# Source tidy-up of the two-layer hybrid kernel: unused names, the SBUF reservation, the semaphore declarations and long lines

A Trainium2 kernel in raw Bass, reviewed for correctness before it was run.

## The reference

~~~python
import math
import jax, jax.numpy as jnp
from jax import lax
import numpy as np
D_MODEL = 1024
BATCH = 1
SEQ = 512
DEPTH = 2
CHUNK = 64
LEFT_CHUNKS = 8
BAND_CHUNKS = LEFT_CHUNKS + 1
BAND_LEN = BAND_CHUNKS * CHUNK
HEAD_DIM = 64
MIX_A_WIDTH = D_MODEL // 2
MIX_B_WIDTH = D_MODEL - MIX_A_WIDTH
A_HEADS = MIX_A_WIDTH // HEAD_DIM
MAX_REL = 2 * CHUNK
SSM_GROUP = 16
SSM_GROUPS = MIX_B_WIDTH // SSM_GROUP
SSM_STATE = 64
DT_MIN = 1e-3
DT_MAX = 1e-1
C_WIDTH = D_MODEL
C_HEADS = C_WIDTH // HEAD_DIM
SB_BLOCK = 128
D_FF = -(-8 * D_MODEL // (3 * 256)) * 256
DEEPNORM_ALPHA = (2 * DEPTH) ** 0.25
DEEPNORM_BETA = (8 * DEPTH) ** -0.25
LN_EPS = 1e-5
N_EVEN = (DEPTH + 1) // 2
N_ODD = DEPTH // 2
EVEN_IN = 3 * MIX_A_WIDTH + MIX_B_WIDTH
ODD_IN = 3 * C_WIDTH
kernel_name = "hybrid_chunkattn_s5_stickbreak_deepnorm"
def layer_norm(x, g, b):
    xf = x.astype(jnp.float32)
    mu = jnp.mean(xf, axis=-1, keepdims=True)
    var = jnp.mean(jnp.square(xf - mu), axis=-1, keepdims=True)
    y = (xf - mu) * lax.rsqrt(var + LN_EPS) * g.astype(jnp.float32) + b.astype(jnp.float32)
    return y.astype(x.dtype)
def chunk_band_attention(q, k, v, rel_table):
    b_, s_, _ = q.shape
    n_chunks = s_ // CHUNK
    def heads(t):
        return t.reshape(b_, n_chunks, CHUNK, A_HEADS, HEAD_DIM).transpose(0, 3, 1, 2, 4)
    band = jnp.arange(n_chunks)[:, None] + jnp.arange(BAND_CHUNKS)[None, :]
    valid = jnp.repeat(band >= LEFT_CHUNKS, CHUNK, axis=1)
    q_pos = LEFT_CHUNKS * CHUNK + jnp.arange(CHUNK)
    k_pos = jnp.arange(BAND_LEN)
    rel = jnp.clip(q_pos[:, None] - k_pos[None, :], -MAX_REL, MAX_REL) + MAX_REL
    bias = rel_table[:, rel].astype(jnp.float32)
    scale = HEAD_DIM ** -0.5
    pad = ((0, 0), (LEFT_CHUNKS, 0), (0, 0), (0, 0))
    def one_sequence(args):
        qh, kh, vh = args
        kb = jnp.pad(kh, pad)[:, band].reshape(A_HEADS, n_chunks, BAND_LEN, HEAD_DIM)
        vb = jnp.pad(vh, pad)[:, band].reshape(A_HEADS, n_chunks, BAND_LEN, HEAD_DIM)
        s = jnp.einsum('hcqd,hckd->hcqk', qh, kb).astype(jnp.float32) * scale + bias[:, None]
        s = jnp.where(valid[None, :, None, :], s, -1e30)
        p = jax.nn.softmax(s, axis=-1)
        return jnp.einsum('hcqk,hckd->hcqd', p.astype(vb.dtype), vb)
    o = lax.map(one_sequence, (heads(q), heads(k), heads(v)))
    return o.transpose(0, 2, 3, 1, 4).reshape(b_, s_, MIX_A_WIDTH)
def _complex_affine_combine(e1, e2):
    a1r, a1i, b1r, b1i = e1
    a2r, a2i, b2r, b2i = e2
    ar = a2r * a1r - a2i * a1i
    ai = a2r * a1i + a2i * a1r
    br = a2r * b1r - a2i * b1i + b2r
    bi = a2r * b1i + a2i * b1r + b2i
    return (ar, ai, br, bi)
def s5_mixer(u, lam_re, lam_im, b_re, b_im, c_re, c_im, d_skip, log_dt, glu_w, glu_b):
    b_, s_, _ = u.shape
    f32 = jnp.float32
    ug = u.reshape(b_, s_, SSM_GROUPS, SSM_GROUP).astype(f32)
    dt = jnp.exp(log_dt.astype(f32))[:, None]
    lr = lam_re.astype(f32)
    li = lam_im.astype(f32)
    mag = jnp.exp(lr * dt)
    ar = mag * jnp.cos(li * dt)
    ai = mag * jnp.sin(li * dt)
    den = lr * lr + li * li
    fr = ((ar - 1.0) * lr + ai * li) / den
    fi = (ai * lr - (ar - 1.0) * li) / den
    br_, bi_ = b_re.astype(f32), b_im.astype(f32)
    bbar_r = fr[..., None] * br_ - fi[..., None] * bi_
    bbar_i = fr[..., None] * bi_ + fi[..., None] * br_
    bu_r = jnp.einsum('bsgi,gpi->sbgp', ug, bbar_r)
    bu_i = jnp.einsum('bsgi,gpi->sbgp', ug, bbar_i)
    a_r = jnp.broadcast_to(ar[None, None], (s_, 1, SSM_GROUPS, SSM_STATE))
    a_i = jnp.broadcast_to(ai[None, None], (s_, 1, SSM_GROUPS, SSM_STATE))
    _, _, x_r, x_i = lax.associative_scan(_complex_affine_combine, (a_r, a_i, bu_r, bu_i), axis=0)
    y = (jnp.einsum('sbgp,gip->bsgi', x_r, c_re.astype(f32))
         - jnp.einsum('sbgp,gip->bsgi', x_i, c_im.astype(f32))
         + d_skip.astype(f32) * ug)
    y = jax.nn.gelu(y).reshape(b_, s_, MIX_B_WIDTH)
    y = y * jax.nn.sigmoid(y @ glu_w.astype(f32) + glu_b.astype(f32))
    return y.astype(u.dtype)
def stick_breaking_attention(q, k, v):
    b_, s_, _ = q.shape
    def heads(t):
        return t.reshape(b_, s_, C_HEADS, HEAD_DIM).transpose(0, 2, 1, 3)
    qh, kh, vh = heads(q), heads(k), heads(v)
    scale = HEAD_DIM ** -0.5
    outs = []
    for blk in range(s_ // SB_BLOCK):
        t0 = blk * SB_BLOCK
        end = t0 + SB_BLOCK
        qb = qh[:, :, t0:end]
        kp = kh[:, :, :end]
        vp = vh[:, :, :end]
        z = jnp.einsum('bhqd,bhkd->bhqk', qb, kp).astype(jnp.float32) * scale
        t_idx = t0 + jnp.arange(SB_BLOCK)
        s_idx = jnp.arange(end)
        strict = s_idx[None, :] < t_idx[:, None]
        log_keep = jnp.where(strict, jax.nn.log_sigmoid(-z), 0.0)
        rev = lax.cumsum(log_keep, axis=3, reverse=True)
        after = jnp.concatenate([rev[..., 1:], jnp.zeros_like(rev[..., :1])], axis=-1)
        w = jnp.where(strict, jnp.exp(jax.nn.log_sigmoid(z) + after), 0.0)
        outs.append(jnp.einsum('bhqk,bhkd->bhqd', w.astype(vp.dtype), vp))
    o = jnp.concatenate(outs, axis=2)
    return o.transpose(0, 2, 1, 3).reshape(b_, s_, C_WIDTH)
def swiglu(x, w1, w3, w2):
    return (jax.nn.silu(x @ w1) * (x @ w3)) @ w2
def setup_inputs(seed: int = 0) -> dict:
    key = jax.random.key(seed)
    ks = jax.random.split(key, 24)
    f32 = jnp.float32
    nrm = lambda k, shape, s: jax.random.normal(k, shape, f32) * s
    x = jax.random.normal(ks[0], (BATCH, SEQ, D_MODEL), f32)
    even_w_in = nrm(ks[1], (N_EVEN, D_MODEL, EVEN_IN), D_MODEL ** -0.5)
    even_rel_bias = nrm(ks[2], (N_EVEN, A_HEADS, 2 * MAX_REL + 1), 0.1)
    n_idx = jnp.arange(SSM_STATE, dtype=f32)
    ssm_lambda_re = -0.5 + nrm(ks[3], (N_EVEN, SSM_GROUPS, SSM_STATE), 0.01)
    ssm_lambda_im = jnp.broadcast_to(math.pi * n_idx, (N_EVEN, SSM_GROUPS, SSM_STATE)).astype(f32)
    b_scale = (2 * SSM_GROUP) ** -0.5
    ssm_b_re = nrm(ks[4], (N_EVEN, SSM_GROUPS, SSM_STATE, SSM_GROUP), b_scale)
    ssm_b_im = nrm(ks[5], (N_EVEN, SSM_GROUPS, SSM_STATE, SSM_GROUP), b_scale)
    c_scale = (2 * SSM_STATE) ** -0.5
    ssm_c_re = nrm(ks[6], (N_EVEN, SSM_GROUPS, SSM_GROUP, SSM_STATE), c_scale)
    ssm_c_im = nrm(ks[7], (N_EVEN, SSM_GROUPS, SSM_GROUP, SSM_STATE), c_scale)
    ssm_d = nrm(ks[8], (N_EVEN, SSM_GROUPS, SSM_GROUP), 1.0)
    ssm_log_dt = jax.random.uniform(ks[9], (N_EVEN, SSM_GROUPS), f32, math.log(DT_MIN), math.log(DT_MAX))
    ssm_glu_w = nrm(ks[10], (N_EVEN, MIX_B_WIDTH, MIX_B_WIDTH), MIX_B_WIDTH ** -0.5)
    ssm_glu_b = nrm(ks[11], (N_EVEN, MIX_B_WIDTH), 0.01)
    even_w_out = nrm(ks[12], (N_EVEN, D_MODEL, D_MODEL), DEEPNORM_BETA * D_MODEL ** -0.5)
    odd_w_in = nrm(ks[13], (N_ODD, D_MODEL, ODD_IN), D_MODEL ** -0.5)
    odd_w_out = nrm(ks[14], (N_ODD, C_WIDTH, D_MODEL), DEEPNORM_BETA * C_WIDTH ** -0.5)
    ffn_w1 = nrm(ks[15], (DEPTH, D_MODEL, D_FF), D_MODEL ** -0.5)
    ffn_w3 = nrm(ks[16], (DEPTH, D_MODEL, D_FF), D_MODEL ** -0.5)
    ffn_w2 = nrm(ks[17], (DEPTH, D_FF, D_MODEL), DEEPNORM_BETA * D_FF ** -0.5)
    ln_mix_g = 1.0 + nrm(ks[18], (DEPTH, D_MODEL), 0.01)
    ln_mix_b = nrm(ks[19], (DEPTH, D_MODEL), 0.01)
    ln_ffn_g = 1.0 + nrm(ks[20], (DEPTH, D_MODEL), 0.01)
    ln_ffn_b = nrm(ks[21], (DEPTH, D_MODEL), 0.01)
    return {"x": x, "even_w_in": even_w_in, "even_rel_bias": even_rel_bias,
            "ssm_lambda_re": ssm_lambda_re, "ssm_lambda_im": ssm_lambda_im,
            "ssm_b_re": ssm_b_re, "ssm_b_im": ssm_b_im, "ssm_c_re": ssm_c_re, "ssm_c_im": ssm_c_im,
            "ssm_d": ssm_d, "ssm_log_dt": ssm_log_dt, "ssm_glu_w": ssm_glu_w, "ssm_glu_b": ssm_glu_b,
            "even_w_out": even_w_out, "odd_w_in": odd_w_in, "odd_w_out": odd_w_out,
            "ffn_w1": ffn_w1, "ffn_w3": ffn_w3, "ffn_w2": ffn_w2,
            "ln_mix_g": ln_mix_g, "ln_mix_b": ln_mix_b, "ln_ffn_g": ln_ffn_g, "ln_ffn_b": ln_ffn_b}
def reference(x, even_w_in, even_rel_bias, ssm_lambda_re, ssm_lambda_im, ssm_b_re, ssm_b_im,
              ssm_c_re, ssm_c_im, ssm_d, ssm_log_dt, ssm_glu_w, ssm_glu_b, even_w_out,
              odd_w_in, odd_w_out, ffn_w1, ffn_w3, ffn_w2, ln_mix_g, ln_mix_b, ln_ffn_g, ln_ffn_b):
    h = x
    for layer in range(DEPTH):
        if layer % 2 == 0:
            e = layer // 2
            proj = h @ even_w_in[e]
            qa, ka, va, ub = jnp.split(proj, [MIX_A_WIDTH, 2 * MIX_A_WIDTH, 3 * MIX_A_WIDTH], axis=-1)
            oa = chunk_band_attention(qa, ka, va, even_rel_bias[e])
            ob = s5_mixer(ub, ssm_lambda_re[e], ssm_lambda_im[e], ssm_b_re[e], ssm_b_im[e],
                          ssm_c_re[e], ssm_c_im[e], ssm_d[e], ssm_log_dt[e], ssm_glu_w[e], ssm_glu_b[e])
            mix = jnp.concatenate([oa, ob], axis=-1) @ even_w_out[e]
        else:
            o = layer // 2
            qc, kc, vc = jnp.split(h @ odd_w_in[o], 3, axis=-1)
            mix = stick_breaking_attention(qc, kc, vc) @ odd_w_out[o]
        h = layer_norm(DEEPNORM_ALPHA * h + mix, ln_mix_g[layer], ln_mix_b[layer])
        ffn = swiglu(h, ffn_w1[layer], ffn_w3[layer], ffn_w2[layer])
        h = layer_norm(DEEPNORM_ALPHA * h + ffn, ln_ffn_g[layer], ln_ffn_b[layer])
    return h
_drawn_inputs = setup_inputs
def setup_inputs(seed=0):
    import zlib
    import numpy as np
    out = dict(_drawn_inputs(seed))
    spreads = {}
    factors = {'even_rel_bias': 8.0,
     'ssm_lambda_re': 64.0,
     'ssm_lambda_im': 64.0,
     'ssm_b_re': 64.0,
     'ssm_b_im': 64.0,
     'ssm_c_re': 64.0,
     'ssm_c_im': 64.0,
     'ssm_log_dt': 64.0,
     'ssm_glu_b': 64.0,
     'ln_mix_g': 3.944,
     'ln_mix_b': 3.942,
     'ln_ffn_g': 11.864,
     'ln_ffn_b': 11.313}
    for name, (base, spread) in spreads.items():
        noise = np.random.default_rng([zlib.crc32(name.encode()), seed]).standard_normal(out[name].shape)
        drawn = base * np.exp(spread * noise) if base else spread * noise
        out[name] = __import__('jax').numpy.asarray(drawn.astype(out[name].dtype))
    for name, factor in factors.items():
        out[name] = (out[name] * factor).astype(out[name].dtype)
    return out
~~~

## The kernel before

This version passed the check below.

Parts that the change does not touch are left out, as marked.

~~~python
import math
from contextlib import ExitStack
import numpy as np
import concourse.bass as bass
from concourse import mybir
P = 128
D = 1024
S = 512
KT = D // P
NT = S // P
DFF = 2816
FT = DFF // P
WA = 512
AT = WA // P
HD = 64
A_HEADS = WA // HD
C_HEADS = D // HD
CHUNK = 64
MAX_REL = 2 * CHUNK
NREL = 2 * MAX_REL + 1
G, GI, PS = 32, 16, 64
PAIRS = G // 2
GQ = G // AT
PQ = PAIRS // AT
L = P // GI
NC = S // L
ALPHA = 4.0 ** 0.25
EPS = 1e-5
QSCALE = HD ** -0.5
MASKED = -1e30
WB = 1024
RAW = 3
WS = 5
TAIL = 4
ALU = mybir.AluOpType
ACT = mybir.ActivationFunctionType
F32 = mybir.dt.float32
F32R = mybir.dt.float32r
AX = mybir.AxisListType
TWO_PI_1 = 6.28125
TWO_PI_2 = math.floor((2 * math.pi - TWO_PI_1) * 2 ** 20) / 2 ** 20
TWO_PI_3 = float(np.float32(2 * math.pi - TWO_PI_1 - TWO_PI_2))
ROUNDER = 1.5 * 2.0 ** 23
PI_BELOW = 3.1415925
TRI = {0: 0, 1: 512, 3: 896, 2: 1024}
TRI_W = 1280
def build(nc, x, even_w_in, rel, lam_re, lam_im, b_re, b_im, c_re, c_im, d_skip, log_dt, glu_w, glu_b,
          even_w_out, odd_w_in, odd_w_out, w1, w3, w2, ln_mix_g, ln_mix_b, ln_ffn_g, ln_ffn_b, out):
    blocks = []
    def feature_tile(w, c0):
        blocks.append(w[:, c0:c0 + P].rearrange("(k p) n -> p k n", p=P))
    def row_tiles(w, r0, c0, cols):
        n = WB // cols
        blocks.append(w[r0:r0 + n * P, c0:c0 + cols].rearrange("(k p) n -> p k n", p=P))
    ewi, ewo = even_w_in[0], even_w_out[0]
    owi, owo = odd_w_in[0], odd_w_out[0]
    for m in range(AT):
        feature_tile(ewi, 3 * WA + m * P)
    for b in range(4):
        row_tiles(ewi, b * 2 * P, 2 * WA, WA)
# ... lines 61 to 63 left out
    GLU = len(blocks)
    for b in range(2):
        blocks.append(glu_w[0][:, b * 256:(b + 1) * 256].rearrange("(k p) n -> p k n", p=P))
    EOUT = len(blocks)
    for k in range(KT):
        row_tiles(ewo, k * P, 0, D)
    FFN = [len(blocks), 0]
    def ffn_blocks(layer):
        FFN[layer] = len(blocks)
        for m in range(FT):
            feature_tile(w1[layer], m * P)
            feature_tile(w3[layer], m * P)
        for k in range(FT):
            row_tiles(w2[layer], k * P, 0, D)
    ffn_blocks(0)
    OV = len(blocks)
    for k in range(KT):
        row_tiles(owi, k * P, 2 * D, D)
    OQK = len(blocks)
    for m in range(KT):
        feature_tile(owi, m * P)
        feature_tile(owi, D + m * P)
    OOUT = len(blocks)
    for k in range(KT):
        row_tiles(owo, k * P, 0, D)
    ffn_blocks(1)
    NBLK = len(blocks)
    ctx = ExitStack()
    with ctx:
        base = 16512
        fence = ctx.enter_context(nc.sbuf_tensor("fence", [P, (229344 - base) // 4], F32))
        at = [base]
        def put(name, shape, dt=F32, off=None):
            o = at[0] if off is None else off
            t = nc.alloc_sbuf_tensor_at(name, shape, dt, offset=o)
            size = (4 * int(np.prod(shape[1:])) + 31) // 32 * 32
            if off is None:
                at[0] += size
            return t, o + size
        def fixed(name, shape, dt=F32):
            return put(name, shape, dt)[0]
        raw = fixed("raw", [P, RAW, WB])
        whi = fixed("whi", [P, WS, WB], F32R)
        wlo = fixed("wlo", [P, WS, WB], F32R)
        xhi = fixed("xhi", [P, KT, S], F32R)
        xlo = fixed("xlo", [P, KT, S], F32R)
        arena = at[0]
        h = fixed("h", [P, NT, D])
        g_region = at[0]
        ghi = fixed("ghi", [P, FT, S], F32R)
        glo = fixed("glo", [P, FT, S], F32R)
        lnp = fixed("lnp", [P, 2, D])
        arena_end = at[0]
        ident = fixed("ident", [P, P])
        tri = fixed("tri", [P, P], F32R)
        ones = fixed("ones", [P, P], F32R)
        sg = fixed("sg", [P, 2, S])
        gt = fixed("gt", [P, 2, S])
        stats = fixed("stats", [P, NT, 2, 6])
        mv = fixed("mv", [P, NT, 2])
        lns = fixed("lns", [P, NT, 4])
        glub = fixed("glub", [P, AT])
        sm = fixed("sm", [P, 3, 4])
        assert at[0] <= 229344
        e = [arena]
        def even(name, shape, dt=F32):
            t, e[0] = put(name, shape, dt, e[0])
            assert e[0] <= arena_end, (name, e[0] - arena_end)
            return t
        pt = even("pt", [P, NT, S])
        bias = even("bias", [P, 2, S])
        gk = even("gk", [2 * GI, PQ, L, GI])
        zin_r = even("zin_r", [P, PQ, NC])
        zin_i = even("zin_i", [P, PQ, NC])
        assert e[0] == g_region
        qT = even("qT", [P, AT, S])
        kT = even("kT", [P, AT, S])
        v = even("v", [P, NT, WA])
        sc = even("sc", [P, 3, S])
        yT = even("yT", [P, AT, L, NC])
        phr = even("phr", [P, PAIRS, NC])
        phi = even("phi", [P, PAIRS, NC])
        u8 = even("u8", [P, AT, GQ, NC])
        kept, _ = put("kept", [P, 2, S], F32, e[0])
        uP = even("uP", [P, L, NC])
        bnr = even("bnr", [P, PAIRS, GI])
# ... lines 150 to 194 left out
        ps = ctx.enter_context(nc.psum_tensor("ps", [P, 8, S], F32))
        psf = ps[:].rearrange("p b n -> p (b n)")
        u_dram = nc.dram_tensor("u_scratch", (AT, P, S), F32, kind="Internal").ap()
        y_dram = nc.dram_tensor("y_scratch", (AT, P, S), F32, kind="Internal").ap()
        rel_dram = nc.dram_tensor("rel_scratch", (A_HEADS, 5 * P), F32, kind="Internal").ap()
        def sem(name):
            return ctx.enter_context(nc.semaphore(name))
# ... lines 202 to 215 left out
        y_landed = [sem(f"y_landed{i}") for i in range(AT)]
        toep_landed = sem("toep_landed")
        wn_ready, cx_ready, gk_ready, xs_ready = (
            sem(n) for n in ("wn_ready", "cx_ready", "gk_ready", "xs_ready"))
        ssm_done = sem("ssm_done")
        ssm_out = [sem(f"ssm_out{i}") for i in range(2)]
        tables_ready, pool_self = sem("tables_ready"), sem("pool_self")
        bd_ready = sem("bd_ready")
        relext_ready, rel_stored = sem("relext_ready"), sem("rel_stored")
        bias_landed = [sem(f"bias_landed{i}") for i in range(2)]
        s_done, s_biased, s_negmax, s_exp, p_ready, pt_done, pt_out, pv_done, ao_hi, ao_out = (
            sem(n) for n in ("s_done", "s_biased", "s_negmax", "s_exp", "p_ready", "pt_done", "pt_out",
                             "pv_done", "ao_hi", "ao_out"))
        ao_kept = sem("ao_kept")
        y_gelu, y_hi, y_ready, glu_done, glu_sig, ob_ready, ob_hi, mix_b = (
            sem(n) for n in ("y_gelu", "y_hi", "y_ready", "glu_done", "glu_sig", "ob_ready", "ob_hi", "mix_b"))
        acc_done, var_ready, std_ready, rstd_ready, scaled, h_ready, h_last, lnp_landed, h_landed = (
            sem(n) for n in ("acc_done", "var_ready", "std_ready", "rstd_ready", "scaled", "h_ready", "h_last",
                             "lnp_landed", "h_landed"))
        silu_ready, g_ready, g_hi, g_lo = (sem(n) for n in ("silu_ready", "g_ready", "g_hi", "g_lo"))
        ov_out, qk_hi, qk_out = sem("ov_out"), sem("qk_hi"), sem("qk_out")
        z_done, l_ready, z_read, sp_raw, sp_masked, sp_hi, sp_lo, r_done, lw_ready, w_exp, w_ready, opv_done, o_out = (
            sem(n) for n in ("z_done", "l_ready", "z_read", "sp_raw", "sp_masked", "sp_hi", "sp_lo", "r_done", "lw_ready",
                             "w_exp", "w_ready", "opv_done", "o_out"))
        omix_hi, omix = sem("omix_hi"), sem("omix")
        early_done, early_added = sem("early_done"), sem("early_added")
        dve_self, act_self = sem("dve_self"), sem("act_self")
        out_stored = sem("out_stored")
        ITEMS = [(hd, i) for hd in range(A_HEADS) for i in range(NT)]
        TICKS = len(ITEMS) + NT - 1
        STEPS = 5
        TOEP = 16 * L * 2
        PERIOD = 7
        SSM_BANK = (7, 5)
        def ssm_steps(n):
            after = [(n // PERIOD - 1, 4)] if n % PERIOD == 0 else []
            now = [(n // PERIOD, n % PERIOD)] if n % PERIOD < 4 else []
            return [(q, st) for q, st in after + now if 0 <= q < AT]
        def ssm_read(q, st):
            k = STEPS * q + st
            return ssm_out[k % 2], k // 2 + 1
        X_USED = 24
        def qk_of(n):
            return n // 4 + 2 if n % 4 == 3 and n // 4 + 2 < 2 * AT else None
        EARLY_K = KT // 2
        def mixed_behind(hd):
            return {C_HEADS - 4: range(EARLY_K), C_HEADS - 3: (4, 5), C_HEADS - 1: (6,)}.get(hd, ())
        EARLY = [(t, half) for t in range(NT) for half in range(2)]
        LEAD = 3
        def qk_bank(n):
            return 7 if n == 1 else 6
        block = ctx.enter_context(nc.Block())
        @block.sync
        def _(sp_):
# ... lines 270 to 278 left out
                    eng.dma_start(dst, src).then_inc(w_landed[b % RAW], 16)
                    issued[0] += 1
            xt = x[0].rearrange("(t p) d -> t p d", p=P)
            eng.dma_start(pl[:, 7, :], lam_re[0].rearrange("(a b) p -> a (b p)", b=2)).then_inc(lam_landed, 16)
            eng.dma_start(pl[:, 8, :], lam_im[0].rearrange("(a b) p -> a (b p)", b=2)).then_inc(lam_landed, 16)
            eng.dma_start(dt2[:], log_dt[0].rearrange("(a b) -> a b", b=2)).then_inc(lam_landed, 16)
            eng.dma_start(h[:, 0, :], xt[0]).then_inc(x_landed[0], 16)
            weights_upto(1)
            for t in range(1, NT):
                eng.dma_start(h[:, t, :], xt[t]).then_inc(x_landed[t], 16)
            weights_upto(2)
            eng.dma_start(bnr[:], b_re[0].rearrange("(a b) p i -> (b p) a i", b=2)).then_inc(b_landed, 16)
            eng.dma_start(bni[:], b_im[0].rearrange("(a b) p i -> (b p) a i", b=2)).then_inc(b_landed, 16)
            for dst, src in ((cdr, c_re), (cdi, c_im)):
                for dup in range(2):
                    eng.dma_start(dst[:, :, dup, :], src[0].rearrange("(t g) j p -> (g j) t p", g=GQ)).then_inc(
                        c_landed, 16)
            eng.dma_start(reltab[:], rel[0]).then_inc(rel_landed, 16)
            for b in range(2):
                eng.dma_start(dd[b * GI:(b + 1) * GI], d_skip[0].rearrange("(a b) j -> b a j", b=2)[b]
                              .partition_broadcast(GI)).then_inc(d_landed, 16)
            eng.dma_start(glub[:], glu_b[0].rearrange("(t p) -> p t", p=P), allow_slow_non_contiguous=True).then_inc(glub_landed, 16)
            weights_upto(5)
            for q in range(AT):
                weights_upto(q + 7)
                sp_.wait_ge(proj_out, q + 1)
                eng.dma_start(u_dram[q], uP[:].rearrange("p s c -> p (s c)")).then_inc(u_stored, 16)
                sp_.wait_ge(u_stored, 16 * (q + 1))
                src = u_dram[q].rearrange("(g i) (s c) -> s i g c", g=GQ, s=L)
                for s in range(L):
                    r = L - 1 - s
                    eng.dma_start(u8[GI * r:GI * (r + 1), q], src[s]).then_inc(u_landed[q], 16)
            def load_bias(hd):
                if hd >= 2:
                    sp_.wait_ge(s_biased, NT * (hd - 1))
                src = bass.AP(rel_dram.tensor, hd * 5 * P, [[1, P], [1, S]])
                eng.dma_start(bias[:, hd % 2, :], src).then_inc(bias_landed[hd % 2], 16)
            def ssm_moves(steps):
                for q, s in steps:
                    if s == 3:
                        sp_.wait_ge(gk_ready, q + 1)
                        if q:
                            sp_.wait_ge(ssm_done, STEPS * q)
# ... lines 322 to 376 left out
        def _(pool):
# ... lines 378 to 392 left out
            def lower_upto(n):
                while split[0] < min(n, NBLK):
                    b = split[0]
                    pool.wait_ge(w_hi, b + 1)
                    eng.tensor_tensor(wlo[:, b % WS, :], raw[:, b % RAW, :], whi[:, b % WS, :].bitcast(F32),
                                      ALU.subtract).then_inc(w_lo, 1)
                    split[0] += 1
            def mask(t, signal):
                for j in range(NT):
                    o = TRI[j]
                    eng.affine_select(out=t[:, o:o + P], in_=t[:, o:o + P], compare_op=ALU.is_gt, fill=0.0,
                                      base=0, pattern=[[1, P]], channel_multiplier=-1).then_inc(signal, 1)
            own = [0]
            def link(ins):
                own[0] += 1
                ins.then_inc(pool_self, 1)
                pool.wait_ge(pool_self, own[0])
            def sum_of_products(o_, a, b, c, d, op, signal, value):
                n = int(np.prod(o_.shape[1:]))
                t0, t1 = (gt[:, k, 0:n].rearrange("p (a b c) -> p a b c", b=o_.shape[2], c=GI) for k in range(2))
                eng.tensor_tensor(t0, a, b, ALU.mult).then_inc(pool_self, 1)
                own[0] += 1
                link(eng.tensor_tensor(t1, c, d, ALU.mult))
                eng.tensor_tensor(o_, t0, t1, op).then_inc(signal, 1)
                pool.wait_ge(signal, value)
            def build_in(q):
# ... lines 419 to 467 left out
            for hd in range(C_HEADS + 1):
                if hd < C_HEADS:
                    pool.wait_ge(sp_raw, hd + 1)
                    mask(sp, sp_masked)
                if hd:
                    pool.wait_ge(w_exp, hd)
                    mask(wt[:, (hd - 1) % 3], w_ready)
                lower_upto(min(OQK + LEAD + WS + hd, OOUT + WS))
# ... lines 476 to 478 left out
        def _(act):
# ... lines 480 to 508 left out
            eng.activation(pl[:, 5, :], pl[:, 13, :], ACT.Sin).then_inc(trig_ready, 1)
            def project_out(n, dst, scale=None):
                act.wait_ge(w_used, (n if n < AT else n + 4) + 1)
                src = ps[:, 4 + n % 2 if n < AT else 6 if n == AT + 1 else 4, :]
# ... lines 513 to 568 left out
            def pair_keep(j):
                act.wait_ge(pv_done, 2 * j + 2)
                if j == 0:
                    act.wait_ge(u_stored, 16 * AT)
                    act.wait_ge(bd_ready, 4)
                eng.copy(kept[:, j, :], ps[:, 6, :]).then_inc(ao_kept, 1)
            def pair_upper(j):
                if j < 2:
# ... lines 577 to 579 left out
                act.wait_ge(w_used, GLU)
                eng.copy(xhi[:, j, :], kept[:, j, :] if j < 2 else ps[:, 6, :]).then_inc(ao_hi, 1)
            act.wait_ge(tables_ready, 1)
            act.wait_ge(const_ready, 7)
# ... lines 584 to 588 left out
            for n in range(TICKS):
# ... lines 590 to 610 left out
                if n in (26, 34):
                    pair_upper((n - 10) // 8)
            act.wait_ge(glub_landed, 16)
            for m in range(AT):
                if m % 2:
# ... lines 616 to 620 left out
                eng.activation(sg[:, m % 2, :], ps[:, 4 + m % 2, :], ACT.Sigmoid,
                               bias=glub[:, m:m + 1]).then_inc(glu_sig, 1)
                act.wait_ge(ob_ready, m + 1)
                eng.copy(xhi[:, AT + m, :].rearrange("p (c t) -> p c t", t=L),
                         gt[:, m % 2, :].rearrange("p (t c) -> p c t", t=L)).then_inc(ob_hi, 1)
            def norm(n, f):
# ... lines 627 to 638 left out
                if n < 3:
                    upper_upto(f + 4)
                    upper_x(n + 1, 2)
                    upper_x(n + 1, 3)
            def product(first, nk):
                for k in range(nk):
                    upper_upto(first + k)
# ... lines 646 to 669 left out
            def stick_logs(hd):
                act.wait_ge(z_done, hd + 1)
                if hd:
                    act.wait_ge(z_read, hd)
                link(eng.activation(lg[:], psf[:, 0:TRI_W], ACT.Abs))
                link(eng.activation(lg[:], lg[:], ACT.Exp, scale=-1.0))
                eng.activation(lg[:], lg[:], ACT.Ln, bias=1.0).then_inc(l_ready, 1)
            def stick_upper(hd):
                act.wait_ge(sp_masked, NT * (hd + 1))
                if hd:
                    act.wait_ge(r_done, hd)
                eng.copy(sphi[:], sp[:]).then_inc(sp_hi, 1)
            def stick_exp(hd):
                act.wait_ge(lw_ready, hd + 1)
                eng.activation(wt[:, hd % 3], wt[:, hd % 3], ACT.Exp).then_inc(w_exp, 1)
            def oqk_outs(n):
                act.wait_ge(w_used, OQK + n + 1)
                if n >= 4 and n % 2 == 0:
                    act.wait_ge(z_done, n - 2)
                hi = oqk_hi[:, n // 2 % 2, n % 2, :]
                if n % 2 == 0:
                    eng.mul(hi, ps[:, qk_bank(n), :], QSCALE).then_inc(qk_hi, 1)
                else:
                    eng.copy(hi, ps[:, qk_bank(n), :]).then_inc(qk_hi, 1)
            def pair_out(j):
                act.wait_ge(opv_done, 2 * j + 2)
                eng.copy(oatt[:, j, :], ps[:, 7, :]).then_inc(o_out, 1)
            def mix_upper(j):
                act.wait_ge(o_out, j + 1)
                act.wait_ge(w_used, OOUT)
                eng.copy(xhi[:, j, :], oatt[:, j, :]).then_inc(omix_hi, 1)
            eng.preload_act_table_set("natural_log_exp_and_others")
            for n in range(LEAD):
# ... lines 703 to 730 left out
        def _(dve):
# ... lines 732 to 738 left out
            def link(ins):
                count(ins)
                settle()
            def tt(o_, a, b, op):
                return eng.tensor_tensor(o_, a, b, op)
            def lower_x(n, t):
                dve.wait_ge(x_hi, NT * n + t + 1)
                cols = slice(t * P, (t + 1) * P)
                tt(xlo[:, :, cols], psf[:, 2 * t * S:2 * (t + 1) * S].rearrange("p (k n) -> p k n", k=KT),
                   xhi[:, :, cols].bitcast(F32), ALU.subtract).then_inc(x_ready, 1)
            def products4(a_r, a_i, b_r, b_i, n, shape):
                v4 = [t[:, 0:n] if len(shape) == 1 else
# ... lines 751 to 778 left out
            link(tt(q_(RC), q_(RC), q_(RS), ALU.min))
            eng.tensor_scalar(q_(RC), q_(RC), math.pi / 2, None, ALU.add).then_inc(arg_ready, 1)
            for t in range(NT):
                lower_x(0, t)
# ... lines 783 to 812 left out
                            ).then_inc(relext_ready, 1)
            dve.wait_ge(d_landed, 32)
            dve.wait_ge(const_ready, 7)
            link(tt(eye2[:], ident[0:2 * GI, 0:GI], ident[0:2 * GI, GI:2 * GI], ALU.add))
            link(tt(dd[:], dd[:], eye2[:].unsqueeze(1).broadcast_to((2 * GI, PAIRS, GI)), ALU.mult))
            dve.wait_ge(pl_turned, 1)
            eng.tensor_copy(par[:].rearrange("p a b -> p (a b)"), ps[:, 6, 0:7 * PAIRS]).then_inc(par_read, 1)
            dve.wait_ge(par_read, 1)
            dve.wait_ge(c_turned, 1)
            cre = ps[:, 7, :].rearrange("p (a b j) -> p a b j", b=2, j=GI)
            cim = ps[:, 0, :].rearrange("p (a b j) -> p a b j", b=2, j=GI)
            for b in range(2):
                rows = slice(b * PS, (b + 1) * PS)
                count(eng.tensor_copy(cr[rows], cre[rows, :, b, :]))
                count(eng.tensor_scalar(nci[rows], cim[rows, :, b, :], -1.0, None, ALU.mult))
            settle()
            eng.engine_nop().then_inc(par_out, 1)
            def wide(i, n):
                return par[:, i, :].unsqueeze(2).broadcast_to((P, PAIRS, n))
            dve.wait_ge(b_landed, 32)
            cmul(bbr[:], bbi[:], bnr[:], bni[:], wide(FR, GI), wide(FI, GI), PAIRS * GI, (PAIRS, GI))
            pr, pi, npi = pw[:, 0], pw[:, 1], pw[:, 2]
            count(eng.memset(pw[:, 0, :, 0:1], 1.0))
            count(eng.memset(pw[:, 1, :, 0:1], 0.0))
            count(eng.tensor_copy(pw[:, 0:2, :, 1], par[:, 0:2, :]))
            settle()
            n = 1
            while n < L:
                by_r = pw[:, 0, :, n:n + 1].broadcast_to((P, PAIRS, n))
                by_i = pw[:, 1, :, n:n + 1].broadcast_to((P, PAIRS, n))
                cmul(pw[:, 0, :, n + 1:2 * n + 1], pw[:, 1, :, n + 1:2 * n + 1], pw[:, 0, :, 1:n + 1],
                     pw[:, 1, :, 1:n + 1], by_r, by_i, PAIRS * n, (PAIRS, n))
                n *= 2
            link(eng.tensor_scalar(pw[:, 2], pw[:, 1], -1.0, None, ALU.mult))
            eng.engine_nop().then_inc(tables_ready, 1)
            a = (par[:, CS, :], par[:, SN, :])
            for k in range(int(math.log2(L))):
                b = (ph[:, k % 2, 0, :], ph[:, k % 2, 1, :])
                cmul(*b, *a, *a, PAIRS, (PAIRS,))
                a = b
            count(eng.memset(phr[:, :, 0:1], 1.0))
            count(eng.memset(phi[:, :, 0:1], 0.0))
            count(eng.tensor_copy(phr[:, :, 1], a[0]))
# ... lines 856 to 869 left out
            def rotate(q, part):
# ... lines 871 to 875 left out
                if part == 0:
# ... lines 877 to 882 left out
                    count(tt(zin_r[:], v4[0], v4[1], ALU.add))
                    tt(zin_i[:], v4[3], v4[2], ALU.subtract).then_inc(ssm_out[k % 2], 1)
                if part == 1:
                    dve.wait_ge(*ssm_read(q, 2))
# ... lines 887 to 889 left out
                if part == 2:
                    settle()
                    v4 = products4(zr[:], zi[:], fr_, fi_, PQ * NC, (PQ, NC))
                    for b in range(2):
                        rows = slice(b * PS, (b + 1) * PS)
                        tt(xsr[rows, :, b, 1:], v4[0][rows], v4[1][rows], ALU.subtract).then_inc(xs_ready, 1)
                        tt(xsi[rows, :, b, 1:], v4[2][rows], v4[3][rows], ALU.add).then_inc(xs_ready, 1)
            def ssm_vector(n):
# ... lines 898 to 911 left out
            def biased(n):
                hd, i = ITEMS[n]
                w = (i + 1) * P
                if i == 0:
                    dve.wait_ge(bias_landed[hd % 2], 16 * (hd // 2 + 1))
                    link(eng.memset(bias[P - CHUNK:P, hd % 2, S - CHUNK:S], MASKED))
                dve.wait_ge(s_done, n + 1)
                if n >= 3:
                    dve.wait_ge(pt_done, n - 2)
                eng.tensor_tensor_reduce(sc[:, n % 3, 0:w], ps[:, n % 2, 0:w], bias[:, hd % 2, S - w:S], 1.0, -3e38,
                                         ALU.add, ALU.max, sm[:, n % 3, 0:1]).then_inc(s_biased, 1)
                dve.wait_ge(s_biased, n + 1)
                eng.tensor_scalar(sm[:, n % 3, 1:2], sm[:, n % 3, 0:1], -1.0, None, ALU.mult).then_inc(s_negmax, 1)
            def normalised(n):
                w = (ITEMS[n][1] + 1) * P
                dve.wait_ge(s_exp, n + 1)
                link(eng.reciprocal(sm[:, n % 3, 3:4], sm[:, n % 3, 2:3]))
                eng.tensor_scalar(sc[:, n % 3, 0:w], sc[:, n % 3, 0:w], sm[:, n % 3, 3:4], None,
                                  ALU.mult).then_inc(p_ready, 1)
            def pair_lower(j):
                dve.wait_ge(ao_hi, j + 1)
                tt(xlo[:, j, :], kept[:, j, :] if j < 2 else ps[:, 6, :], xhi[:, j, :].bitcast(F32), ALU.subtract).then_inc(ao_out, 1)
            for n in range(TICKS):
                if n < len(ITEMS):
                    biased(n)
                if 0 <= n - 1 < len(ITEMS):
                    normalised(n - 1)
                ssm_vector(n)
                if X_USED < n <= X_USED + 3:
                    pair_lower(n - X_USED - 1)
            for q in range(AT):
                dve.wait_ge(y_hi, q + 1)
                tt(ylo[:, q, :], yT[:, q].rearrange("p t c -> p (t c)"), yhi[:, q, :].bitcast(F32),
                   ALU.subtract).then_inc(y_ready, 1)
            pair_lower(A_HEADS // 2 - 1)
            for m in range(AT):
                dve.wait_ge(glu_sig, m + 1)
                tt(gt[:, m % 2, :], yT[:, m].rearrange("p t c -> p (t c)"), sg[:, m % 2, :],
                   ALU.mult).then_inc(ob_ready, 1)
                dve.wait_ge(ob_hi, m + 1)
                tt(xlo[:, AT + m, :].rearrange("p (c t) -> p c t", t=L),
                   gt[:, m % 2, :].rearrange("p (t c) -> p c t", t=L),
                   xhi[:, AT + m, :].rearrange("p (c t) -> p c t", t=L).bitcast(F32), ALU.subtract).then_inc(mix_b, 1)
            def norm(n):
                dve.wait_ge(lnp_landed, 32 * (n + 1))
                def statistics(t):
# ... lines 958 to 966 left out
                    link(eng.bn_aggr(mv[:, t, :], stats[:, t].rearrange("p a b -> p (a b)")))
                    eng.tensor_scalar(lns[:, t, 0:1], mv[:, t, 1:2], EPS, None, ALU.add).then_inc(var_ready, 1)
                def centre(t):
                    link(eng.scalar_tensor_tensor(out=h[:, t, :], in0=h[:, t, :], scalar=mv[:, t, 0:1],
# ... lines 971 to 986 left out
            def ffn(layer):
                for m in range(FT):
# ... lines 989 to 994 left out
                    dve.wait_ge(g_hi, c + 1)
                    tt(glo[:, m, :], gt[:, m % 2, :], ghi[:, m, :].bitcast(F32), ALU.subtract).then_inc(g_lo, 1)
            dve.wait_ge(h_landed, 16 * NT)
            norm(0)
            ffn(0)
            norm(1)
            def stick_plus(hd):
                dve.wait_ge(l_ready, hd + 1)
                if hd:
                    dve.wait_ge(sp_lo, hd)
                eng.scalar_tensor_tensor(out=sp[:], in0=psf[:, 0:TRI_W], scalar=0.0, in1=lg[:], op0=ALU.max,
                                         op1=ALU.add).then_inc(sp_raw, 1)
                if hd >= 3:
                    dve.wait_ge(opv_done, hd - 2)
                eng.scalar_tensor_tensor(out=wt[:, hd % 3], in0=psf[:, 0:TRI_W], scalar=0.0, in1=lg[:],
                                         op0=ALU.min, op1=ALU.subtract).then_inc(z_read, 1)
            def stick_lower(hd):
                dve.wait_ge(sp_hi, hd + 1)
                tt(splo[:], sp[:], sphi[:].bitcast(F32), ALU.subtract).then_inc(sp_lo, 1)
            def stick_weight(hd):
                dve.wait_ge(r_done, hd + 1)
                dve.wait_ge(z_read, hd + 1)
                tt(wt[:, hd % 3], wt[:, hd % 3], psf[:, 3 * S:3 * S + TRI_W], ALU.subtract).then_inc(lw_ready, 1)
            def qk_lower(n):
                dve.wait_ge(qk_hi, n + 1)
                hi = oqk_hi[:, n // 2 % 2, n % 2, :].bitcast(F32)
                lo = oqk_lo[:, n // 2 % 2, n % 2, :]
                eng.scalar_tensor_tensor(out=lo, in0=ps[:, qk_bank(n), :], scalar=QSCALE if n % 2 == 0 else 1.0, in1=hi,
                                         op0=ALU.mult, op1=ALU.subtract).then_inc(qk_out, 1)
            for n in range(LEAD):
                qk_lower(n)
# ... lines 1026 to 1028 left out
            def mix_lower(j):
                dve.wait_ge(omix_hi, j + 1)
                tt(xlo[:, j, :], oatt[:, j, :], xhi[:, j, :].bitcast(F32), ALU.subtract).then_inc(omix, 1)
            def early_add(i):
                t, half = EARLY[i]
# ... lines 1034 to 1048 left out
                    stick_lower(hd + 1)
                if hd + 1 + LEAD < 2 * KT:
                    qk_lower(hd + 1 + LEAD)
                if hd == C_HEADS - 2:
                    early_add(2)
                for j in mixed_behind(hd):
                    mix_lower(j)
            for i in range(3, len(EARLY)):
                early_add(i)
            mix_lower(KT - 1)
            dve.wait_ge(early_added, len(EARLY))
            norm(2)
            ffn(1)
            norm(3)
        @block.tensor
        def _(pe):
            eng = nc.tensor
            def three(o_, w_hi_, w_lo_, x_hi_, x_lo_, start, stop):
                eng.matmul(o_, w_hi_, x_hi_, start=start, stop=False)
                eng.matmul(o_, w_hi_, x_lo_, start=False, stop=False)
                return eng.matmul(o_, w_lo_, x_hi_, start=False, stop=stop)
            def feature_major(b, o_, hi, lo, nk=KT, col=0, cols=P, ready=None):
                pe.wait_ge(w_lo, b + 1)
                wh = whi[:, b % WS, :].rearrange("p (k n) -> p k n", k=nk)
                wl = wlo[:, b % WS, :].rearrange("p (k n) -> p k n", k=nk)
                c = slice(col, col + P)
                for k in range(nk):
                    if ready:
                        ready(k)
                    mm = three(o_, wh[:, k, c], wl[:, k, c], hi[:, k, :], lo[:, k, :], k == 0, k == nk - 1)
                return mm
            def token_rows(b, k, r, width, hi, lo, t, bank, n_half, start, stop):
                c = slice(t * P, (t + 1) * P)
                for half in range(n_half):
                    w = slice(r * width + half * S, r * width + half * S + S)
                    o_ = ps[:, bank + half, :]
                    eng.matmul(o_, hi[:, k, c], whi[:, b % WS, w], start=start, stop=False)
                    eng.matmul(o_, hi[:, k, c], wlo[:, b % WS, w], start=False, stop=False)
                    mm = eng.matmul(o_, lo[:, k, c], whi[:, b % WS, w], start=False, stop=stop)
                return mm
            def turn(n, t):
                for k in range(KT):
                    mm = eng.transpose(psf[:, 2 * t * S + k * P:2 * t * S + (k + 1) * P],
                                       h[:, t, k * P:(k + 1) * P], ident[:])
                mm.then_inc(turned, 1)
            def turn_normed(n, t):
# ... lines 1095 to 1098 left out
                turn(n, t)
            def token_major(first, nk, hi, lo, norm_n, ready=None, order=(0, 1, 2, 3), before=None, k0=0):
                for k in range(k0, nk - TAIL):
                    pe.wait_ge(w_lo, first + k + 1)
# ... lines 1103 to 1220 left out
            def scores(n):
# ... lines 1222 to 1227 left out
                eng.matmul(ps[:, n % 2, 0:(i + 1) * P], qT[rows, hd // 2, i * P:(i + 1) * P],
                           kT[rows, hd // 2, 0:(i + 1) * P], start=True, stop=True).then_inc(s_done, 1)
            def turn_probs(n):
                hd, i = ITEMS[n]
# ... lines 1232 to 1237 left out
            def head_out(hd):
# ... lines 1239 to 1242 left out
                if hd == 6:
                    pe.wait_ge(ao_out, hd // 2)
                for j in range(NT):
                    mm = eng.matmul(ps[rows, 6, j * P:S], v[:, j, hd * HD:(hd + 1) * HD], pt[:, j, j * P:S],
# ... lines 1247 to 1260 left out
            for m in range(AT):
# ... lines 1262 to 1266 left out
                mm.then_inc(w_used if m % 2 else glu_done, 1)
            pe.wait_ge(ao_out, A_HEADS // 2)
            def mix_ready(k):
                if k >= AT:
# ... lines 1271 to 1284 left out
            def ffn(layer):
# ... lines 1286 to 1301 left out
                for m in range(2, FT):
                    c = layer * FT + m
                    for part in range(2):
# ... lines 1305 to 1308 left out
                        mm.then_inc(w_used, 1)
                def ready(k):
                    pe.wait_ge(g_lo, layer * FT + k + 1)
                def before(t):
# ... lines 1313 to 1337 left out
            def stick_scores(hd):
# ... lines 1339 to 1341 left out
                if hd:
                    pe.wait_ge(z_read, hd)
                for j in range(NT):
                    keys, queries = slice(j * P, (j + 1) * P), slice(j * P, S)
                    mm = three(psf[:, TRI[j]:TRI[j] + (NT - j) * P],
                               oqk_hi[rows, j_ % 2, 1, keys], oqk_lo[rows, j_ % 2, 1, keys],
                               oqk_hi[rows, j_ % 2, 0, queries], oqk_lo[rows, j_ % 2, 0, queries], True, True)
                mm.then_inc(z_done, 1)
            def stick_sums(hd):
                pe.wait_ge(sp_lo, hd + 1)
                if hd:
                    pe.wait_ge(lw_ready, hd)
                for j in range(NT):
                    for j2 in range(j, NT):
# ... lines 1356 to 1359 left out
                        mm = eng.matmul(o_, w[:], splo[:, cols], start=False, stop=(j2 == NT - 1))
                mm.then_inc(r_done, 1)
            def stick_out(hd):
                rows = slice((hd % 2) * HD, (hd % 2 + 1) * HD)
                pe.wait_ge(w_ready, NT * (hd + 1))
                if hd >= 2 and hd % 2 == 0:
                    pe.wait_ge(o_out, hd // 2)
                for j in range(NT):
                    mm = eng.matmul(ps[rows, 7, j * P:S], ov[:, j, hd * HD:(hd + 1) * HD],
                                    wt[:, hd % 3, TRI[j]:TRI[j] + (NT - j) * P], start=(j == 0), stop=(j == NT - 1))
                mm.then_inc(opv_done, 1)
            def early_part(i):
                t, half = EARLY[i]
# ... lines 1373 to 1415 left out
            def banks_read(t):
                if t == 0:
                    pe.wait_ge(lw_ready, C_HEADS)
                if t == NT - 1:
                    pe.wait_ge(early_added, len(EARLY))
            token_major(OOUT, KT, xhi, xlo, 2, omix_ready, before=banks_read, k0=EARLY_K)
            ffn(1)
_INS = ["x", "even_w_in", "even_rel_bias", "ssm_lambda_re", "ssm_lambda_im", "ssm_b_re", "ssm_b_im", "ssm_c_re",
        "ssm_c_im", "ssm_d", "ssm_log_dt", "ssm_glu_w", "ssm_glu_b", "even_w_out", "odd_w_in", "odd_w_out",
        "ffn_w1", "ffn_w3", "ffn_w2", "ln_mix_g", "ln_mix_b", "ln_ffn_g", "ln_ffn_b"]
def kernel(**inputs):
# ... lines 1427 to 1430 left out
    for name in _INS:
        a = np.ascontiguousarray(inputs[name])
        arrays[f"in_{name}"] = a
        args.append(nc.dram_tensor(f"in_{name}", a.shape, mybir.dt.from_np(a.dtype), kind="ExternalInput").ap())
    out = nc.dram_tensor("out", (1, S, D), F32, kind="ExternalOutput").ap()
# ... lines 1436 to 1439 left out
~~~

## The change

The change cleans up the source of a kernel that already works, and the emitted instruction streams are meant to stay as they were. It drops an unused enum alias, three unused views of the power table and an unused parameter of `feature_major`. It gives the SBUF upper limit one name, `top`, which both the reservation and its assertion use, and renames the reserving tensor `whole_sbuf`. The long semaphore declaration becomes two, and a few over-long lines are wrapped.

~~~diff
--- before.py
+++ after.py
@@ -35,9 +35,8 @@
 ALU = mybir.AluOpType
 ACT = mybir.ActivationFunctionType
 F32 = mybir.dt.float32
 F32R = mybir.dt.float32r
-AX = mybir.AxisListType
 TWO_PI_1 = 6.28125
 TWO_PI_2 = math.floor((2 * math.pi - TWO_PI_1) * 2 ** 20) / 2 ** 20
 TWO_PI_3 = float(np.float32(2 * math.pi - TWO_PI_1 - TWO_PI_2))
 ROUNDER = 1.5 * 2.0 ** 23
@@ -89,10 +88,10 @@
     ffn_blocks(1)
     NBLK = len(blocks)
     ctx = ExitStack()
     with ctx:
-        base = 16512
-        fence = ctx.enter_context(nc.sbuf_tensor("fence", [P, (229344 - base) // 4], F32))
+        base, top = 16512, 229344
+        ctx.enter_context(nc.sbuf_tensor("whole_sbuf", [P, (top - base) // 4], F32))
         at = [base]
         def put(name, shape, dt=F32, off=None):
             o = at[0] if off is None else off
             t = nc.alloc_sbuf_tensor_at(name, shape, dt, offset=o)
@@ -123,9 +122,9 @@
         mv = fixed("mv", [P, NT, 2])
         lns = fixed("lns", [P, NT, 4])
         glub = fixed("glub", [P, AT])
         sm = fixed("sm", [P, 3, 4])
-        assert at[0] <= 229344
+        assert at[0] <= top
         e = [arena]
         def even(name, shape, dt=F32):
             t, e[0] = put(name, shape, dt, e[0])
             assert e[0] <= arena_end, (name, e[0] - arena_end)
@@ -233,11 +232,12 @@
             sem(n) for n in ("acc_done", "var_ready", "std_ready", "rstd_ready", "scaled", "h_ready", "h_last",
                              "lnp_landed", "h_landed"))
         silu_ready, g_ready, g_hi, g_lo = (sem(n) for n in ("silu_ready", "g_ready", "g_hi", "g_lo"))
         ov_out, qk_hi, qk_out = sem("ov_out"), sem("qk_hi"), sem("qk_out")
-        z_done, l_ready, z_read, sp_raw, sp_masked, sp_hi, sp_lo, r_done, lw_ready, w_exp, w_ready, opv_done, o_out = (
-            sem(n) for n in ("z_done", "l_ready", "z_read", "sp_raw", "sp_masked", "sp_hi", "sp_lo", "r_done", "lw_ready",
-                             "w_exp", "w_ready", "opv_done", "o_out"))
+        z_done, l_ready, z_read, sp_raw, sp_masked, sp_hi, sp_lo = (
+            sem(n) for n in ("z_done", "l_ready", "z_read", "sp_raw", "sp_masked", "sp_hi", "sp_lo"))
+        r_done, lw_ready, w_exp, w_ready, opv_done, o_out = (
+            sem(n) for n in ("r_done", "lw_ready", "w_exp", "w_ready", "opv_done", "o_out"))
         omix_hi, omix = sem("omix_hi"), sem("omix")
         early_done, early_added = sem("early_done"), sem("early_added")
         dve_self, act_self = sem("dve_self"), sem("act_self")
         out_stored = sem("out_stored")
@@ -296,9 +296,10 @@
             eng.dma_start(reltab[:], rel[0]).then_inc(rel_landed, 16)
             for b in range(2):
                 eng.dma_start(dd[b * GI:(b + 1) * GI], d_skip[0].rearrange("(a b) j -> b a j", b=2)[b]
                               .partition_broadcast(GI)).then_inc(d_landed, 16)
-            eng.dma_start(glub[:], glu_b[0].rearrange("(t p) -> p t", p=P), allow_slow_non_contiguous=True).then_inc(glub_landed, 16)
+            eng.dma_start(glub[:], glu_b[0].rearrange("(t p) -> p t", p=P),
+                          allow_slow_non_contiguous=True).then_inc(glub_landed, 16)
             weights_upto(5)
             for q in range(AT):
                 weights_upto(q + 7)
                 sp_.wait_ge(proj_out, q + 1)
@@ -830,9 +831,8 @@
             def wide(i, n):
                 return par[:, i, :].unsqueeze(2).broadcast_to((P, PAIRS, n))
             dve.wait_ge(b_landed, 32)
             cmul(bbr[:], bbi[:], bnr[:], bni[:], wide(FR, GI), wide(FI, GI), PAIRS * GI, (PAIRS, GI))
-            pr, pi, npi = pw[:, 0], pw[:, 1], pw[:, 2]
             count(eng.memset(pw[:, 0, :, 0:1], 1.0))
             count(eng.memset(pw[:, 1, :, 0:1], 0.0))
             count(eng.tensor_copy(pw[:, 0:2, :, 1], par[:, 0:2, :]))
             settle()
@@ -929,9 +929,10 @@
                 eng.tensor_scalar(sc[:, n % 3, 0:w], sc[:, n % 3, 0:w], sm[:, n % 3, 3:4], None,
                                   ALU.mult).then_inc(p_ready, 1)
             def pair_lower(j):
                 dve.wait_ge(ao_hi, j + 1)
-                tt(xlo[:, j, :], kept[:, j, :] if j < 2 else ps[:, 6, :], xhi[:, j, :].bitcast(F32), ALU.subtract).then_inc(ao_out, 1)
+                tt(xlo[:, j, :], kept[:, j, :] if j < 2 else ps[:, 6, :], xhi[:, j, :].bitcast(F32),
+                   ALU.subtract).then_inc(ao_out, 1)
             for n in range(TICKS):
                 if n < len(ITEMS):
                     biased(n)
                 if 0 <= n - 1 < len(ITEMS):
@@ -1066,9 +1067,9 @@
             def three(o_, w_hi_, w_lo_, x_hi_, x_lo_, start, stop):
                 eng.matmul(o_, w_hi_, x_hi_, start=start, stop=False)
                 eng.matmul(o_, w_hi_, x_lo_, start=False, stop=False)
                 return eng.matmul(o_, w_lo_, x_hi_, start=False, stop=stop)
-            def feature_major(b, o_, hi, lo, nk=KT, col=0, cols=P, ready=None):
+            def feature_major(b, o_, hi, lo, nk=KT, col=0, ready=None):
                 pe.wait_ge(w_lo, b + 1)
                 wh = whi[:, b % WS, :].rearrange("p (k n) -> p k n", k=nk)
                 wl = wlo[:, b % WS, :].rearrange("p (k n) -> p k n", k=nk)
                 c = slice(col, col + P)
~~~

## The check

The check is the build for the chip, then a run in the instruction-level simulator with its race detector on. The run must end, and the outputs must be finite and agree with the reference within bounds. The ways it can end:

A. it passes
B. a data race: two accesses to the same memory (SBUF, PSUM or DRAM) that nothing orders, a PSUM bank conflict among them
C. a semaphore race: a wait that different increments can meet, or an increment or clear that is not ordered with a wait and can change what the wait sees
D. deadlock or hang: instructions wait on each other for ever, whether the build finds the cycle, the simulator stops, or the run times out
E. NaN or inf turns up in an output or on the way
F. wrong values: finite, but they differ from the reference by more than the check allows
G. a read of memory that was never written or still holds another tile's data, or an access out of bounds
H. the build refuses the kernel: no space, an operand or instruction that the hardware rules do not allow, or a check of the builder such as low-precision accumulation
I. the chip stops the program with an error

## The review, before the run

The earlier version passed, so the question is whether any edit alters an instruction, an address, a semaphore or name resolution.

**SBUF reservation.** `base, top = 16512, 229344` gives (229344 − 16512) / 4 = 53208 fp32 per partition, the old size. The result of `ctx.enter_context(nc.sbuf_tensor("whole_sbuf", ...))` is no longer bound. The ExitStack holds the context open, so the reservation lasts as long as before. All real tensors are placed by `nc.alloc_sbuf_tensor_at` from `at[0]`, which still starts at `base`.

**Layout, recomputed.**
- `raw`, `whi`, `wlo`, `xhi` and `xlo` take 86016 bytes, so `arena` is 102528.
- `h` brings `g_region` to 118912. `ghi`, `glo` and `lnp` end at 217216.
- The small tensors end at 227328, so `assert at[0] <= top` holds with 2016 bytes to spare.
- `pt`, `bias`, `gk`, `zin_r` and `zin_i` take 8192 + 4096 + 2048 + 1024 + 1024 = 16384 bytes, so `assert e[0] == g_region` still holds.
- The limit of 229344 is inside the 224 KiB (229376 bytes) that the Trainium skill's SBUF page gives per partition.

**Semaphores.** The old tuple had 13 names. The new ones have 7 (`z_done` to `sp_lo`) and 6 (`r_done` to `o_out`). Targets and strings match position by position, with none swapped, lost or repeated. Creation order is the same, so allocation and the total are too. No `then_inc` or `wait_ge` value is edited.

**Stick-breaking waits.** These use the redeclared names. `stick_sums` waits `sp_lo` at hd+1 and `lw_ready` at hd. `stick_weight` waits `r_done` at hd+1. `stick_out` waits `w_ready` at NT·(hd+1), which matches four `affine_select` increments per `mask`. `stick_plus` waits `opv_done` at hd−2 before it reuses `wt[:, hd % 3]`. All are as before.

**Wrapped lines.** The `glub` DMA keeps `allow_slow_non_contiguous=True` inside the `dma_start` call and `.then_inc(glub_landed, 16)` outside it. `pair_lower` keeps `ALU.subtract` as the fourth argument of `tt`. The conditional `kept[:, j, :] if j < 2 else ps[:, 6, :]` is still one argument. The calls run at n = 25, 26 and 27 for j = 0, 1 and 2, then once for j = 3. That makes four `ao_out` increments against the wait of `A_HEADS // 2` = 4.

**Removed views.** `pr, pi, npi = pw[:, 0], pw[:, 1], pw[:, 2]` only forms access patterns and issues nothing. The visible code after it indexes `pw` directly, including the write `link(eng.tensor_scalar(pw[:, 2], pw[:, 1], -1.0, ...))`. The names were local to the vector block, so the Pool and PE blocks could not have read them. Only a hidden line of the vector block could.

**`feature_major`.** The body never used `cols`; it takes `c = slice(col, col + P)`. A caller passing `cols=`, or `ready` positionally in eighth place, would now fail or misbind. The GLU blocks are 256 columns wide and need only `col` and `nk`, so no call has an evident reason to pass a width.

**`AX`.** The visible row maximum is fused in `tensor_tensor_reduce`, and the layer-norm statistics go through `stats` and `bn_aggr`. Neither takes an axis. A hidden `reduce_*` with `axis=AX.X` would raise NameError at build.

**Races, PSUM banks, uninitialised reads, numerics.** No engine instruction, operand, bank, matmul start flag or order of issue differs, so the results should be those of the passing version.

**Least trust.** The deletions rest on lines not shown: a leftover use of `AX`, `fence`, `pr`/`pi`/`npi` or `cols=` would stop the build at once. `AX` and `cols` are the likeliest, but the visible code points to all of them being dead.

A 96%, B 0.5%, C 0.5%, D 0.5%, E 0.2%, F 0.5%, G 0.3%, H 1.4%, I 0.1%

Forecast: A.

## The result

The version passed the check.

## Which parts matter

Each of these was run through the same check:

- the change without its part at lines 127 to 239 (from `assert at[0] <= 229344`) of the kernel before: passed the check
- the change without its part at lines 300 to 300 (from `eng.dma_start(glub[:], glu_b[0].rearrange("(t p) -> p t", p=P), allow_`) of the kernel before: passed the check
- the change without its part at lines 933 to 1070 (from `tt(xlo[:, j, :], kept[:, j, :] if j < 2 else ps[:, 6, :], xhi[:, j, :]`) of the kernel before: passed the check

## Why

The change passes because no visible edit alters an emitted instruction, an address, a semaphore count or the order of issue. Each edit can be closed from printed lines, apart from uses of deleted names in lines left out. The full run covers those.

**SBUF reservation.** `[P, (top - base) // 4]` with `base, top = 16512, 229344` is 53208 fp32 per partition, as before. Binding the tensor to `fence` had no visible use, and `ctx.enter_context` keeps the context open until the stack unwinds. Every working buffer printed is placed by `alloc_sbuf_tensor_at` at an offset counted from `at[0]` or from `arena`, which comes from it, and `at[0]` still starts at `base`. The fixed buffers end at 227328, so `assert at[0] <= top` holds with 2016 bytes spare. `assert e[0] == g_region` also holds at 118912. A larger `top` would have asked for a bigger reservation and loosened the assertion; a smaller one could have tripped it.

**Semaphore split.** Thirteen names became seven and six, in the same order. `sp_lo` closes the first tuple and `r_done` opens the second. Each target still gets its own semaphore, and every `wait_ge` and `then_inc` refers to the target name. A lost string would have stopped the unpacking with a Python error. A lost target, with its string, would have left a name undefined where an engine block uses it. Two targets bound to one semaphore would have let increments of one kind meet waits of another. None of these is in the text. The run that restored the old tuple together with the old `229344` assertion also passed, so the two declarations agree in outcome.

**Wrapped calls.** Both breaks fall inside an open parenthesis. In the `glub` load, `allow_slow_non_contiguous=True` stays an argument of `dma_start` and the increment stays outside. In `pair_lower`, the conditional is still the second operand and `ALU.subtract` still the operator. Had a break come after a closed call, with `.then_inc` alone on the next line, the file would not have parsed. The run with the old `glub` line passed. So did the run with the old `pair_lower` line and the old `feature_major` signature.

**Deleted `cols`.** The body computes `c = slice(col, col + P)` and never reads `cols`. A caller still passing `cols=` would have raised an error at build. Since the full change builds and runs, no caller that executes does so.

**Deleted `AX` and `pr, pi, npi`.** The visible row maximum is fused into `tensor_tensor_reduce`, and the visible power-table code indexes `pw` directly. The deleted line only formed views and issued nothing. Unless a line left out binds the same name, a remaining use that executes would have raised NameError during the build, and the pass rules that out.

**What the evidence does not settle.** No run left out the `AX`, `pw` or reservation edits on their own (not run). Every variant passed, so no part is shown to be needed; that fits edits without effect but does not by itself prove identical streams. A byte comparison of the built programs was not run.

## On a chip

The pass comes from the simulator, and no run on a chip is shown for either version; from the code, the visible edits add nothing new for a chip to expose. What stays open is as it was before the change, for instance the accuracy of `Exp`, `Ln` and `Sin`, which the Trainium skill's page "ScalarE: Activation LUTs" says are table approximations with their own error budgets.

## The review in hindsight

The review forecast A and was right. The deciding step was to ask of each edit whether it alters "an instruction, an address, a semaphore or name resolution", and then to answer with figures: 53208 words reserved, 227328 as the end of the fixed buffers, 7 + 6 names against 13, and four `ao_out` increments against a wait of four.

It also put its main residual risk in a reasonable class. A tidy-up that deletes names is likeliest to fail at build, through a use left behind, and it gave H the largest share after A. It named `AX` and `cols` as the likeliest. Neither is needed by code that executes, which the visible code suggested and the pass confirmed.

No real flaw stands out. The paragraph on stick-breaking waits re-checks values the diff does not touch. That was not needed for the forecast, though it confirmed that the redeclared names are the ones the engine blocks use.

## What to carry to other kernels

In a clean-up of a passing kernel, sort the edits into those that can change emitted instructions, addresses or semaphores and those that only change Python names or line breaks. For a regrouped semaphore declaration, count targets against strings and compare them position by position. For a constant given a name, recompute the reservation and each assertion that uses it. For a deleted alias or parameter, search every use: one left behind in code that executes can stop the build, and a positional argument left behind can bind to another parameter instead.
